# A change to a kernel

A Trainium2 kernel in raw Bass. Each change is traced through the code before it is run; then its result is given, and at the end why.

## The inputs

From the reference program:

~~~python
D_MODEL = 1024
BATCH = 1
SEQ = 512
DEPTH = 1
EPS = 1e-5
GLA_HEADS = 4
GLA_DK = 128
GLA_DV = 256
GLA_RANK = 16
GLA_TAU = 16.0
GLA_CHUNK = 64
GLA_QK_DIM = GLA_HEADS * GLA_DK
GLA_V_DIM = GLA_HEADS * GLA_DV
SSD_DINNER = 2 * D_MODEL
SSD_HEADDIM = 64
SSD_HEADS = SSD_DINNER // SSD_HEADDIM
SSD_GROUPS = 4
SSD_HPG = SSD_HEADS // SSD_GROUPS
SSD_STATE = 128
SSD_CONV = 4
SSD_CONV_PAD = (1, 2)
SSD_CHUNK = 64
SSD_BC_DIM = SSD_GROUPS * SSD_STATE
SSD_CONV_DIM = SSD_DINNER + 2 * SSD_BC_DIM
N_EXPERTS = 32
TOP_K = 4
D_FF = D_MODEL
SWIGLU_LIMIT = 7.0
SWIGLU_ALPHA = 1.702
MOE_BLOCK = 128
IN_WIDTHS = (GLA_QK_DIM, GLA_QK_DIM, GLA_V_DIM, GLA_V_DIM, GLA_RANK, GLA_RANK,
             SSD_DINNER, SSD_CONV_DIM, 2 * SSD_HEADS, D_MODEL, D_MODEL)
D_IN_PROJ = sum(IN_WIDTHS)
kernel_name = 'hybrid_gla_ssd_moe_block'
_drawn_inputs = setup_inputs
def setup_inputs(seed: int = 0) -> dict:
    key = jax.random.key(seed)
    ks = iter(jax.random.split(key, 32))
    nrm = lambda shape, scale: jax.random.normal(next(ks), shape, jnp.float32) * scale
    gain = lambda shape: 1.0 + nrm(shape, 0.02)
    L = DEPTH
    u = jax.random.uniform(next(ks), (2, L, SSD_HEADS), jnp.float32)
    dt0 = jnp.exp(u * (math.log(0.1) - math.log(0.001)) + math.log(0.001))
    dt_bias = dt0 + jnp.log(-jnp.expm1(-dt0))
    a_log = jnp.log(jax.random.uniform(next(ks), (2, L, SSD_HEADS), jnp.float32, 1.0, 16.0))
    return {
        'x': nrm((BATCH, SEQ, D_MODEL), 1.0),
        'norm_mix_g': gain((L, D_MODEL)),
        'w_in': nrm((L, D_MODEL, D_IN_PROJ), D_MODEL ** -0.5),
        'gla_fw2_f': nrm((L, GLA_RANK, GLA_QK_DIM), GLA_RANK ** -0.5),
        'gla_fb_f': nrm((L, GLA_QK_DIM), 0.1),
        'gla_fw2_b': nrm((L, GLA_RANK, GLA_QK_DIM), GLA_RANK ** -0.5),
        'gla_fb_b': nrm((L, GLA_QK_DIM), 0.1),
        'gla_norm_g': gain((L, GLA_DV)),
        'conv_w': nrm((L, SSD_CONV, SSD_CONV_DIM), SSD_CONV ** -0.5),
        'conv_b': nrm((L, SSD_CONV_DIM), 0.02),
        'dt_bias_f': dt_bias[0],
        'dt_bias_b': dt_bias[1],
        'a_log_f': a_log[0],
        'a_log_b': a_log[1],
        'ssd_d': 1.0 + nrm((L, SSD_HEADS), 0.1),
        'ssd_norm_g': gain((L, SSD_DINNER)),
        'w_up_gla': nrm((L, GLA_V_DIM, D_MODEL), GLA_V_DIM ** -0.5),
        'w_up_ssd': nrm((L, SSD_DINNER, D_MODEL), SSD_DINNER ** -0.5),
        'w_out': nrm((L, D_MODEL, D_MODEL), D_MODEL ** -0.5),
        'norm_ffn_g': gain((L, D_MODEL)),
        'w_router': nrm((L, D_MODEL, N_EXPERTS), D_MODEL ** -0.5),
        'b_router': nrm((L, N_EXPERTS), 0.01),
        'w1': nrm((L, N_EXPERTS, D_MODEL, 2 * D_FF), D_MODEL ** -0.5),
        'b1': nrm((L, N_EXPERTS, 2 * D_FF), 0.01),
        'w2': nrm((L, N_EXPERTS, D_FF, D_MODEL), D_FF ** -0.5),
        'b2': nrm((L, N_EXPERTS, D_MODEL), 0.01),
        'norm_final_g': gain((D_MODEL,)),
    }
def setup_inputs(seed=0):
    import zlib
    import numpy as np
    out = dict(_drawn_inputs(seed))
    spreads = {}
    factors = {'gla_norm_g': 2.956, 'b1': 8.0, 'b2': 8.0, 'norm_final_g': 2.845}
    for name, (base, spread) in spreads.items():
        noise = np.random.default_rng([zlib.crc32(name.encode()), seed]).standard_normal(out[name].shape)
        drawn = base * np.exp(spread * noise) if base else spread * noise
        out[name] = jnp.asarray(drawn.astype(out[name].dtype))
    for name, factor in factors.items():
        out[name] = (out[name] * factor).astype(out[name].dtype)
    return out
~~~

## The kernel

This version passes the check below. Parts that the changes do not touch are left out, as marked.

~~~python
import numpy as np
from contextlib import ExitStack
import concourse.bass as bass
from concourse import mybir
F32 = mybir.dt.float32
I32 = mybir.dt.int32
F32R = mybir.dt.float32r
U32 = mybir.dt.uint32
ACT = mybir.ActivationFunctionType
ALU = mybir.AluOpType
AX = mybir.AxisListType
P = 128
SEQ = 512
D = 1024
NT = SEQ // P
NK = D // P
EPS = 1e-5
HEADS, DK, DV, RANK, TAU = 4, 128, 256, 16, 16.0
CH = 64
NCH = SEQ // CH
DIN, HD, SH, GR, NS = 2048, 64, 32, 4, 128
HPG = SH // GR
GW = DIN // GR
TAPS = 4
NCT = (DIN + 2 * GR * NS) // P
# ... lines 26 to 35 left out
NE, TOPK, DFF = 32, 4, 1024
# ... lines 37 to 46 left out
KG = P // CH
R_MIX, R_FFN, R_SSD, R_GLA, R_FBF, R_FBB = 0, 8, 16, 32, 34, 38
N_PAR = 42
N_HEAD = (0, 8, 12, 20)
# ... lines 51 to 54 left out
RAWS, SPLIT = 3, 4
# ... lines 56 to 70 left out
def build(nc, x, norm_mix_g, w_in, fw2_f, fb_f, fw2_b, fb_b, gla_norm_g, conv_w, conv_b, dt_bias_f,
          dt_bias_b, a_log_f, a_log_b, ssd_d, ssd_norm_g, w_up_gla, w_up_ssd, w_out, norm_ffn_g,
          w_router, b_router, w1, b1, w2, b2, norm_final_g, out):
    with ExitStack() as ctx:
# ... lines 75 to 81 left out
        ps = ctx.enter_context(nc.psum_tensor("ps", [P, 8, 512], F32))
        cum_d = nc.dram_tensor("cum_rows", (NT, GR, 2, HPG, P), F32).ap()
# ... lines 84 to 87 left out
        ident = sb("ident", P)
# ... lines 89 to 92 left out
        par = sb("par", N_PAR)
        conv_par = sb("conv_par", (TAPS + 1) * NCT)
        consts = sb("consts", 3 * 64 + SH + NE)
        dtb_bc = consts[:, 0:64]
# ... lines 97 to 99 left out
        stat = sb("stat", 64)
# ... lines 101 to 103 left out
        def at(name, off, cols, dt=F32):
# ... lines 105 to 107 left out
        xh, xl = (a[:, :].rearrange("p (k t) -> p k t", k=NK) for a in (xn_hi, xn_lo))
        raw_t = at("unit_raw", AT_RAW, RAWS * D)
        u_high, u_low = at("unit_high", AT_HI, SPLIT * D, F32R), at("unit_low", AT_LO, SPLIT * D, F32R)
        T = at("temps", AT_T, N_ARENA - AT_T)
# ... lines 112 to 159 left out
        raw_in = [sem(f"raw_in{i}") for i in range(RAWS)]
# ... lines 161 to 163 left out
        pc_taken = sem("pc_taken")
        def load(sp, n):
            if n >= RAWS:
                sp.wait_ge(u_lo, n - RAWS + 1)
            w, col, row = sources[n]
            sp.dma_start(raw(n).rearrange("p (k n) -> p k n", k=NK),
                         w[row:row + D, col:col + P].rearrange("(k p) n -> p k n", p=P)).then_inc(raw_in[n % RAWS], 16)
        def split_high(act, n):
            act.wait_ge(raw_in[n % RAWS], 16 * (n // RAWS + 1))
            if N_OUT <= n < N_OUT + 4:
                act.wait_ge(pc_ready, N_UG)
                dst = w0_hi[:, slot_cols(n)]
            else:
                if n >= N_OUT + 4:
                    act.wait_ge(pc_ready, n - 8 + 1)
                elif n >= SPLIT:
                    act.wait_ge(pc_ready, last_piece(n - SPLIT) + 1)
                dst = u_high[:, slot_cols(n)]
            nc.scalar.activation(dst, raw(n), ACT.Copy).then_inc(u_hi, 1)
        def split_low(v, n):
            v.wait_ge(u_hi, n + 1)
            h, l = (w0_hi, w0_lo) if N_OUT <= n < N_OUT + 4 else (u_high, u_low)
            nc.vector.tensor_tensor(l[:, slot_cols(n)], raw(n), h[:, slot_cols(n)].bitcast(F32), ALU.subtract).then_inc(u_lo, 1)
        def three(dst, still, moving, first=True, last=True):
# ... lines 188 to 191 left out
        def tokens(t):
            return slice(t * P, (t + 1) * P)
        def piece(pe, n):
            pe.wait_ge(u_lo, last_unit(n) + 1)
            if n >= 2:
                pe.wait_ge(pc_taken, n - 1)
            t = pieces[n][2]
            for k in range(NK):
                if quad_of(n) is None:
                    still, moving = (unit_high(n)[:, k, :], unit_low(n)[:, k, :]), (xh[:, k, :], xl[:, k, :])
                else:
                    still, moving = (xh[:, k, tokens(t)], xl[:, k, tokens(t)]), (four(u_high, k), four(u_low, k))
                last = three(ps[:, n % 2, :], still, moving, k == 0, k == NK - 1)
            last.then_inc(pc_ready, 1)
        def piece_take(act, n):
            kind, i, j = pieces[n]
            act.wait_ge(pc_ready, n + 1)
# ... lines 209 to 224 stand in the diff
                op = nc.scalar.activation((z_odd if i % 2 else z_even)[:, j, :], src, ACT.Silu)
            elif kind == "x":
                if i:
                    act.wait_ge(cv_taps, 18 * i)
                op = nc.scalar.activation(x_raw[:, j, 1:1 + SEQ], src, ACT.Copy)
# ... lines 230 to 238 left out
            op.then_inc(pc_taken, 1)
        x_in = [sem(f"x_in{t}") for t in range(NT)]
        par_in = sem("par_in")
        bc_in = sem("bc_in")
        small_in = sem("small_in")
        fw_in = sem("fw_in")
        zeroed = sem("zeroed")
# ... lines 246 to 248 left out
        par_ok = sem("par_ok")
        x_sq = sem("x_sq")
        x_ms = sem("x_ms")
        x_sc = sem("x_sc")
        xT_ps = sem("xT_ps")
        xT_hi = sem("xT_hi")
        xT_lo = sem("xT_lo")
# ... lines 256 to 258 left out
        small_a = sem("small_a")
        dtT_ps = sem("dtT_ps")
        gate_ps = sem("gate_ps")
        gate_a = sem("gate_a")
        gate_z = sem("gate_z")
        gate_ls = sem("gate_ls")
        dta_ok = sem("dta_ok")
        cum_ps = sem("cum_ps")
        cum_v = sem("cum_v")
        scan_ok = sem("scan_ok")
        dt_a = sem("dt_a")
        dt_v = sem("dt_v")
        cumT_out = sem("cumT_out")
        g_diff = sem("g_diff")
        g_exp = sem("g_exp")
        g_dec = sem("g_dec")
        g_qk = sem("g_qk")
# ... lines 276 to 280 left out
        st_ok = sem("st_ok")
        o_ps = sem("o_ps")
# ... lines 283 to 300 left out
        lsB = T[:, 0:4096]
        xw3 = T[:, 0:NT * D].rearrange("p (t d) -> p t d", t=NT)
        after_raws = used[0]
        cumg = take(2 * HEADS * SEQ)
        qk0, r0, v0 = take(2 * SEQ), take(2 * SEQ), take(NT * 2 * DV)
        at_lsA = used[0]
        qk1, r1, v1 = take(2 * SEQ), take(2 * SEQ), take(NT * 2 * DV)
        lsA = T[:, at_lsA:at_lsA + 4096]
        qk_w = [[a[:, 0:SEQ], a[:, SEQ:2 * SEQ]] for a in (qk0, qk1)]
        r_w = [a.rearrange("p (j t) -> p j t", j=2) for a in (r0, r1)]
# ... lines 311 to 313 left out
        QS, KS, QI, KD, OFF = range(5)
        g_e = [[take(SEQ) for _ in range(5)] for _ in range(2)]
# ... lines 316 to 321 left out
        dec = take(2 * NT).rearrange("p (d t) -> p d t", d=2)
# ... lines 323 to 327 left out
        reset = take(SEQ)
        wS3 = T[:, at_ge:at_ge + NK * P].rearrange("p (k n) -> p k n", k=NK)
        ws_raw = T[:, at_ge:at_ge + NK * P]
        ws_high, ws_low = (at(n, AT_T + at_ge + i * D, D, F32R) for i, n in ((1, "ws_high"), (2, "ws_low")))
        junk = T[:, at_ge + 3 * D:at_ge + 4 * D]
        lr_T, fw2 = T[:, at_gd:at_gd + SEQ], T[:, at_gd + SEQ:at_gd + 2 * SEQ]
        dt_T = T[:, at_gd + 2 * SEQ:at_gd + 3 * SEQ]
        par_rows = T[:, at_gd + 3 * SEQ:at_gd + 3 * SEQ + 2 * P]
# ... lines 336 to 343 stand in the diff
        def by_chunk(ap):
            return ap.rearrange("p (c i) -> p c i", i=CH)
        def by_tile(ap):
            return ap.rearrange("p (t i) -> p t i", t=NT)
        def by_half(ap):
            return ap.rearrange("p (t u i) -> p t u i", t=NT, u=KG)
# ... lines 350 to 355 left out
        def takes(act, ns):
            for n in ns:
                piece_take(act, n)
                a = quad_of(n)
                if a is None:
                    split_high(act, n + SPLIT)
                elif n == a + 3:
                    for u in range(4):
                        split_high(act, a + SPLIT + u)
        def gla_pe(pe, h):
# ... lines 366 to 368 left out
            def transposes(d):
                pe.wait_ge(g_qk, h * 12 + 6 * d + 1)
# ... lines 371 to 374 left out
                for t in range(NT):
                    last = nc.tensor.transpose(ps[:, 3, t * P:(t + 1) * P], g_e[d][KD][:, t * P:(t + 1) * P], ident[:])
                last.then_inc(kd_ps, 1)
            transposes(0)
# ... lines 379 to 384 stand in the diff
                    i = slice(c * CH, (c + 1) * CH)
                    nc.tensor.matmul(ps[half_rows(c % KG), 2, to:to + CH], g_e[d][KS][:, i], g_e[d][QS][:, i], start=True, stop=True)
                for t in range(NT):
                    off = by_half(g_e[d][OFF])[:, t]
                    last = nc.tensor.matmul(off_at(d)[:, t, :], off[:, d, :], off[:, 1 - d, :], start=True, stop=True)
            last.then_inc(s_ps, 1)
            for n in at_step["score"]:
                piece(pe, n)
            transposes(1)
            for n in at_step["kd"]:
                piece(pe, n)
            pe.wait_ge(s_sel, h * 5 + 5)
            pe.wait_ge(pc_taken, N_HEAD[h - h % 2] + 6)
            if h:
                pe.wait_ge(o_v, h * 6)
            vs = slice((h % 2) * DV, (h % 2 + 1) * DV)
# ... lines 401 to 408 stand in the diff
                    if s:
                        pe.wait_ge(st_ok, h * 6 + 2 * (s - 1) + d + 1)
                        last = nc.tensor.matmul(o_at(t), g_e[d][QI][:, tokens(t)], g_st[d],
# ... lines 412 to 417 left out
            last.then_inc(o_ps, 1)
            for n in at_step["end"]:
                piece(pe, n)
            pe.wait_ge(o_v, h * 6 + 6)
            for j in range(2):
                for t in range(NT):
                    last = nc.tensor.transpose(ps[:, 3 - j, t * P:(t + 1) * P], o_n[:, t, j * P:(j + 1) * P], ident[:])
                last.then_inc(oT_ps, 1)
        def gla_exps(act, h, d):
# ... lines 427 to 432 stand in the diff
            nc.scalar.activation(g_e[d][KS], g_e[d][QS], ACT.Exp, scale=-1.0 / TAU).then_inc(g_exp, 1)
            act.wait_ge(g_exp, h * 10 + 5 * d + 3)
            nc.scalar.activation(g_e[d][QS], g_e[d][QS], ACT.Exp, scale=1.0 / TAU).then_inc(g_exp, 1)
# ... lines 436 to 445 stand in the diff
                nc.scalar.activation(kd_n[:, d], ps[:, 3, :].rearrange("p (t n) -> p t n", t=NT), ACT.Copy).then_inc(kd_ok, 1)
            keep_kd(0)
            takes(act, at_step["score"])
            keep_kd(1)
            takes(act, at_step["kd"])
            if h == 0:
                dt_exps(act)
            takes(act, at_step[0])
            takes(act, at_step[1])
            act.wait_ge(o_ps, h + 1)
            for t in range(NT):
                if t or h:
                    act.wait_ge(o_sq, h * 5 + t)
                nc.scalar.activation(o_junk, ps[:, 4 + t // 2, (t % 2) * DV:(t % 2 + 1) * DV], ACT.Square,
# ... lines 460 to 465 stand in the diff
                takes(act, at_step["end"][:-1])
                split_high(act, at_step["end"][-1] + SPLIT)
                piece_take(act, at_step["end"][-1])
            if h:
                act.wait_ge(o_out, 32 * h)
# ... lines 471 to 511 stand in the diff
            if h:
                v.wait_ge(s_sel, h * 5)
            nc.vector.copy_predicated(s_m, gmask.bitcast(U32), ps[:, 2, :]).then_inc(s_sel, 1)
            for u in range(KG):
# ... lines 516 to 518 left out
            for u in range(KG):
                rows = half_rows(u)
                both = s_m[rows, :].rearrange("p (d t i) -> p d t i", d=2, t=NT)
                nc.vector.tensor_tensor(s_w[rows, :, rows], both[:, 0], both[:, 1], ALU.add).then_inc(s_sel, 1)
            for n in splits["scan"]:
                split_low(v, n)
            for s in range(NT - 1):
                for d in range(2):
                    t = (s, NT - 1 - s)[d]
                    v.wait_ge(st_ps, h * 6 + 2 * s + d + 1)
                    if s == 0:
                        if h:
                            v.wait_ge(st_ok, h * 6)
                        nc.vector.tensor_copy(g_st[d], ps[:, 6 + d, 0:DV]).then_inc(st_ok, 1)
                    else:
                        v.wait_ge(st_ok, h * 6 + 2 * (s - 1) + d + 1)
                        nc.vector.scalar_tensor_tensor(g_st[d], g_st[d], dec[:, d, t:t + 1], ps[:, 6 + d, 0:DV],
                                                       ALU.mult, ALU.add).then_inc(st_ok, 1)
# ... lines 537 to 541 left out
            if h == 0:
                v.wait_ge(dt_a, 7)
                nc.vector.tensor_tensor(dend_n, dend_n, dt_n, ALU.mult).then_inc(cum_v, 1)
                nc.vector.tensor_tensor(cum_n, cum_n, l_, ALU.subtract).then_inc(cum_v, 1)
                v.wait_ge(cum_v, 6)
                v.wait_ge(cumT_out, 16 * 8)
            v.wait_ge(o_sq, h * 5 + 4)
            nc.vector.tensor_scalar(stat[:, 20:24], stat[:, 16:20], 1.0 / DV, EPS, ALU.mult, ALU.add).then_inc(o_v, 1)
            v.wait_ge(o_sq, h * 5 + 5)
            nc.vector.reciprocal(stat[:, 28:32], stat[:, 24:28]).then_inc(o_v, 1)
            v.wait_ge(o_v, h * 6 + 2)
            for t in range(NT):
                nc.vector.tensor_scalar(o_n[:, t, :], ps[:, 4 + t // 2, (t % 2) * DV:(t % 2 + 1) * DV],
# ... lines 555 to 561 stand in the diff
                    v.wait_ge(o_hi_ok, h * 2)
                    v.wait_ge(o_lo_ok, h * 2)
                nc.vector.scalar_tensor_tensor(oT_w[:, j, :], ps[:, 3 - j, :], par[:, R_GLA + j:R_GLA + j + 1], r_w[h % 2][:, j, :],
# ... lines 565 to 567 left out
            if h == HEADS - 1:
                split_low(v, N_GROUP[1] + 3)
            for j in range(2):
                v.wait_ge(o_hi_ok, h * 2 + j + 1)
                nc.vector.tensor_tensor(o_lo[:, j * SEQ:(j + 1) * SEQ], oT_w[:, j, :], o_hi[:, j * SEQ:(j + 1) * SEQ].bitcast(F32),
                                        ALU.subtract).then_inc(o_lo_ok, 1)
# ... lines 574 to 578 left out
        def dt_exps(act):
            act.wait_ge(cum_v, 3)
            nc.scalar.activation(ecum_n, cum_n, ACT.Exp).then_inc(dt_a, 1)
            nc.scalar.activation(dend_n, s_, ACT.Exp).then_inc(dt_a, 1)
            nc.scalar.activation(etot_n, tot_, ACT.Exp).then_inc(dt_a, 1)
# ... lines 584 to 596 stand in the diff
                load(sp, n)
            sp.dma_start(fw2[0:RANK, :], fw2_f).then_inc(fw_in, 16)
            sp.dma_start(fw2[32:32 + RANK, :], fw2_b).then_inc(fw_in, 16)
# ... lines 600 to 606 stand in the diff
                for g in range(GR):
# ... lines 608 to 614 stand in the diff
                if h == HEADS - 2:
                    sp.wait_ge(cumT_out, 16 * 8)
                    load_cum(sp, 0, 3)
                    load_cum(sp, 0, 2)
                    sp.wait_ge(g_diff, 8 * HEADS)
                    sp.wait_ge(g_exp, 10 * (HEADS - 1) + 6)
                    load_cum(sp, 0, 0)
                    load_cum(sp, 0, 1)
        def gla_gpsimd(pool):
            nc.gpsimd.memset(ones[:], 1.0).then_inc(zeroed, 1)
# ... lines 625 to 631 stand in the diff
                                    pattern=[[1, P]], channel_multiplier=-1).then_inc(masks, 1)
            nc.gpsimd.affine_select(out=high[:], in_=ones[:], compare_op=ALU.is_ge, fill=0.0, base=0,
                                    pattern=[[-1, P]], channel_multiplier=1).then_inc(masks, 1)
# ... lines 635 to 688 stand in the diff
            v.wait_ge(par_T, 1)
# ... lines 690 to 717 stand in the diff
                    to = (2 * h + d) * SEQ
                    nc.vector.tensor_scalar(lsA[:, to:to + SEQ], ps[:, (4, 2)[h % 2] + d, :],
# ... lines 720 to 737 stand in the diff
            nc.vector.scalar_tensor_tensor(dt_n, u_, -1.0, e_, ALU.add, ALU.subtract).then_inc(dt_v, 1)
# ... lines 739 to 744 stand in the diff
            v.wait_ge(dt_v, 7)
            nc.vector.scalar_tensor_tensor(dt_n, z_, 0.0, dt_n, ALU.max, ALU.add).then_inc(dt_v, 1)
# ... lines 747 to 767 stand in the diff
            nc.vector.tensor_copy(tot_, ps[:, 7, 0:256].rearrange("p (t h) -> p t h", t=NT)).then_inc(cum_v, 1)
            v.wait_ge(cum_v, 2)
# ... lines 770 to 777 stand in the diff
            for h in range(HEADS):
                gla_dve(v, h)
        def gla_tensor(pe):
            pe.wait_ge(par_in, 16 * 8)
            pe.wait_ge(masks, 1)
# ... lines 783 to 809 stand in the diff
                    last = nc.tensor.matmul(ps[:, (4, 2)[h % 2] + d, :], fw2[r, h * DK:(h + 1) * DK], lr_T[r, :], start=True, stop=True)
# ... lines 811 to 821 stand in the diff
            for t in range(NT):
                for d, m in ((0, low), (1, high)):
                    c0 = t * 64 + d * SH
                    last = nc.tensor.matmul(ps[:, 6, c0:c0 + SH], m[:], a_[:, t, d * SH:(d + 1) * SH], start=True, stop=True)
            last.then_inc(cum_ps, 1)
# ... lines 827 to 838 stand in the diff
        cv_first = sem("cv_first")
# ... lines 840 to 888 left out
        def head_cols(i, t, g, d):
            first = i * NT * 64 + t * 64 + d * SH + g * HPG
# ... lines 891 to 900 left out
        def ssd_pe(pe, g):
# ... lines 902 to 904 left out
            for i in range(5):
# ... lines 906 to 913 left out
                for c in range(4):
                    src = xcT[:, c, tokens(i)] if i < 4 else xcT[:, 4, tokens(c)]
# ... lines 916 to 935 left out
            for s in range(NT):
                for d in range(2):
                    t = step_tiles(s)[d]
                    if s:
# ... lines 940 to 944 left out
                        nc.tensor.matmul(ps[:, 2 + d, :], xcT[:, 5, tokens(t)], s_st[d], start=True, stop=True).then_inc(in_ps, 1)
# ... lines 946 to 960 left out
        def ssd_act(act, g):
            n0 = next_pieces(g)
            def silu(c):
                act.wait_ge(cv_taps, g * 18 + 3 * c + 3)
                nc.scalar.activation(xcT[:, c, :], xcT[:, c, :], ACT.Silu).then_inc(cv_silu, 1)
            def keep_x(i):
# ... lines 967 to 971 left out
                dst = x_n[:, i, :] if i < 4 else b_n.rearrange("p t n -> p (t n)")
                nc.scalar.activation(dst, ps[:, 2 + i % 2, :], ACT.Copy).then_inc(xn_ok, 1)
# ... lines 974 to 988 left out
            for c in range(CTG):
                if g and c == 4:
                    act.wait_ge(in_ps, g * 6)
                nc.scalar.activation(xcT[:, c, :], x_raw[:, c, 1:1 + SEQ], ACT.Identity, scale=cvp[:, 1, c:c + 1],
                                     bias=cvp[:, TAPS, c:c + 1]).then_inc(cv_first, 1)
# ... lines 994 to 1034 left out
        def load_cum(sp, g, t):
            if g:
                sp.wait_ge(yi_ps, 4 * (g - 1) + t + 1)
            src = cum_d.rearrange("t g d h i -> t (g d h i)")[t:t + 1, g * 2 * HPG * P:(g + 1) * 2 * HPG * P]
# ... lines 1039 to 1082 left out
        def ssd_dve(v, g):
# ... lines 1084 to 1117 left out
            def to_end(s):
                for d in range(2):
# ... lines 1120 to 1124 left out
                    dst = (x_e if s else in_w)[d]
# ... lines 1126 to 1297 left out
        def load_up(sp, it, u, to):
            src = w1.rearrange("e k n -> (e k) n")[bass.ds(it % NE * D + u * P, P), :]
            sp.dma_start(slot(to, 1)[:, 0, :], src).then_inc(exp_w[to], 16)
        def load_down(sp, it, u, to):
            src = w2.rearrange("e k n -> (e k) n")[bass.ds(it % NE * DFF + u * 2 * P, 2 * P), :]
# ... lines 1303 to 1374 left out
        chosen, before, e_all, g_dense = (take_b(NT * NE).rearrange("p (t e) -> p t e", t=NT) for _ in range(4))
# ... lines 1376 to 1686 left out
        def experts_sync(sp):
# ... lines 1688 to 1698 left out
            end = after_last(sp)
# ... lines 1700 to 1706 left out
        def experts_gpsimd(pool):
            for it in range(4):
                gather_pool(pool, it, it % 2)
            end = after_last(pool)
# ... lines 1711 to 2128 left out
~~~

## The check

Each version is built for the chip and then run in the instruction-level simulator with its race detector on. The run must end, and the outputs must be finite and agree with the reference within bounds. A version can fail by a data race, a semaphore race, a deadlock, NaN or inf, wrong values, a read of memory that it has not written, or a refusal by the build. The simulator fills memory that was never written with NaN and refuses most reads of bytes that still belong to an earlier tile.

## Change 1, to the kernel above

~~~diff
--- before.py
+++ after.py
@@ -209,16 +209,20 @@
             src = ps[:, n % 2, :]
             if kind in ("q", "k"):
                 if i == 1 and kind == "q":
-                    act.wait_ge(scan_ok, 4 + 2 * HEADS)
+                    act.wait_ge(scan_ok, 4 + 2)
                 if i >= 2:
                     act.wait_ge(g_qk, 12 * (i - 1))
                 op = nc.scalar.activation(qk_w[i % 2]["qk".index(kind)], src, ACT.Copy, scale=DK ** -0.5 if kind == "q" else 1.0)
             elif kind == "v":
+                if i == 1:
+                    act.wait_ge(scan_ok, 4 + 2 * HEADS)
                 op = nc.scalar.activation(v_w[i][:, j, :], src, ACT.Copy)
             elif kind == "r":
                 if i >= 2:
                     act.wait_ge(oT_ok, 2 * (i - 1))
-                op = nc.scalar.activation(r_w[i % 2][:, j, :], src, ACT.Silu)
+                if i == 1:
+                    act.wait_ge(scan_ok, 4 + 4)
+                op = nc.scalar.activation(r_w[i % 2][:, j, :], src, ACT.Silu if i else ACT.Copy)
             elif kind == "z":
                 if i > 1:
                     act.wait_ge(yz_ok, 4 * (i - 1))
@@ -336,8 +340,9 @@
         z_, e_, u_, r_, l_, a_, tot_, s_ = (T[:, at_o + i * NT * 64:at_o + (i + 1) * NT * 64].rearrange("p (t h) -> p t h", t=NT)
                                             for i in range(8))
         cum_T = T[:, at_o + 8 * NT * 64:at_o + 8 * NT * 64 + SEQ]
+        XT_BANK = (6, 7, 4, 5, 2, 3, 0, 1)
         LAST, MID, EDGE = (P - 1, 0), (CH // 2, CH // 2 - 1), (CH - 1, CH)
-        HEAD_PIECES = ({"start": (8, 9), "score": (), "kd": (), 0: (), 1: (10,), "end": (11,)},
+        HEAD_PIECES = ({"start": (), "score": (6,), "kd": (7,), 0: (8,), 1: (9,), "end": (10, 11)},
                        {"start": (12, 13), "score": (14,), "kd": (15,), 0: (16,), 1: (17,), "end": (18, 19)},
                        {"start": (20, 21), "score": (), "kd": (), 0: (), 1: (22,), "end": (23,)},
                        {"start": (24, 25), "score": (26,), "kd": (27,), 0: (28,), 1: (29,), "end": (30, 31, 32, 33)})
@@ -379,6 +384,8 @@
             pe.wait_ge(g_qk, h * 12 + 12)
             if h:
                 pe.wait_ge(st_ok, h * 6)
+            else:
+                pe.wait_ge(cum_v, 4)
             for d in range(2):
                 for c in range(NCH):
                     to = d * 4 * CH + (c // KG) * CH
@@ -401,8 +408,6 @@
             for t in range(NT):
                 nc.tensor.matmul(o_at(t), s_w[:, t, :], v_w[h // 2][:, t, vs], start=t % 2 == 0, stop=False, skip_group_check=True)
             pe.wait_ge(kd_ok, h * 2 + 2)
-            if h == 0:
-                pe.wait_ge(cum_v, 4)
             for s in range(NT):
                 for d in range(2):
                     t = (s, NT - 1 - s)[d]
@@ -427,6 +432,8 @@
             at_b = h * SEQ + d * HEADS * SEQ
             if h:
                 act.wait_ge(o_ps, h)
+            else:
+                act.wait_ge(scan_ok, 4 + 2)
             nc.scalar.activation(g_e[d][QI], cumg[:, at_b:at_b + SEQ], ACT.Exp, scale=1.0 / TAU).then_inc(g_exp, 1)
             act.wait_ge(g_diff, h * 8 + 4 * d + 4)
             nc.scalar.activation(g_e[d][KD], g_e[d][KD], ACT.Exp, scale=1.0 / TAU).then_inc(g_exp, 1)
@@ -436,10 +443,9 @@
             nc.scalar.activation(g_e[d][OFF], g_e[d][OFF], ACT.Exp, scale=1.0 / TAU).then_inc(g_exp, 1)
         def gla_act(act, h):
             at_step = HEAD_PIECES[h]
-            gla_exps(act, h, 0)
-            gla_exps(act, h, 1)
-            if h == 0:
-                takes(act, (6, 7))
+            if h:
+                gla_exps(act, h, 0)
+                gla_exps(act, h, 1)
             takes(act, at_step["start"])
             def keep_kd(d):
                 act.wait_ge(kd_ps, h * 2 + d + 1)
@@ -460,6 +466,9 @@
                                      accum_out=stat[:, 16 + t:17 + t]).then_inc(o_sq, 1)
             act.wait_ge(o_v, h * 6 + 1)
             nc.scalar.activation(stat[:, 24:28], stat[:, 20:24], ACT.Sqrt).then_inc(o_sq, 1)
+            if h == 0:
+                act.wait_ge(pc_taken, 8)
+                nc.scalar.activation(r0, r0, ACT.Silu).then_inc(gate_a, 1)
             if h < HEADS - 1:
                 takes(act, at_step["end"])
             else:
@@ -471,41 +480,49 @@
             for j in range(2):
                 act.wait_ge(oT_ok, h * 2 + j + 1)
                 nc.scalar.activation(o_hi[:, j * SEQ:(j + 1) * SEQ], oT_w[:, j, :], ACT.Copy).then_inc(o_hi_ok, 1)
-        HEAD_SPLITS = ({"d0": (), "d1": (10, 11), "scan": (12, 13), "loop": (), "after": (14,), "o": (15,)},
+        HEAD_SPLITS = ({"d0": (), "d1": (6, 7), "scan": (8, 9), "loop": (10,), "after": (11, 12, 13), "o": (14, 15)},
                        {"d0": (), "d1": (16, 17), "scan": (), "loop": (), "after": (18, 19), "o": (20, 21)},
                        {"d0": (22,), "d1": (23,), "scan": (24, 25), "loop": (), "after": (26,), "o": (27,)},
                        {"d0": (), "d1": (), "scan": (28,), "loop": (29,), "after": (30, 31), "o": (32, 33, 34, 35, 36)})
+        def gla_differences(v, h, d):
+            at_b = h * SEQ + d * HEADS * SEQ
+            b = cumg[:, at_b:at_b + SEQ]
+            if h:
+                v.wait_ge(o_ps, h)
+            else:
+                v.wait_ge(scan_ok, 4 + 2)
+            last = by_tile(b)[:, :, LAST[d]:LAST[d] + 1].broadcast_to([P, NT, P])
+            nc.vector.tensor_tensor(by_tile(g_e[d][KD]), last, by_tile(b), ALU.subtract).then_inc(g_diff, 1)
+            mid = by_chunk(b)[:, :, MID[d]:MID[d] + 1].broadcast_to([P, NCH, CH])
+            nc.vector.tensor_tensor(by_chunk(g_e[d][QS]), by_chunk(b), mid, ALU.subtract).then_inc(g_diff, 1)
+            edge = by_tile(b)[:, :, EDGE[d]:EDGE[d] + 1].broadcast_to([P, NT, CH])
+            off, b4 = by_half(g_e[d][OFF]), by_half(b)
+            nc.vector.tensor_tensor(off[:, :, d, :], edge, b4[:, :, d, :], ALU.subtract).then_inc(g_diff, 1)
+            nc.vector.tensor_tensor(off[:, :, 1 - d, :], b4[:, :, 1 - d, :], edge, ALU.subtract).then_inc(g_diff, 1)
+        def gla_decayed(v, h, d):
+            v.wait_ge(g_exp, h * 10 + 5 * d + 2)
+            if h:
+                v.wait_ge(st_ok, h * 6)
+            nc.vector.tensor_copy(dec[:, d, :].unsqueeze(2), by_tile(g_e[d][QI])[:, :, LAST[d]:LAST[d] + 1]).then_inc(g_dec, 1)
+            q, k = qk_w[h % 2]
+            nc.vector.tensor_tensor(g_e[d][KD], g_e[d][KD], k, ALU.mult).then_inc(g_qk, 1)
+            v.wait_ge(g_dec, h * 2 + d + 1)
+            nc.vector.tensor_tensor(g_e[d][QI], g_e[d][QI], q, ALU.mult).then_inc(g_qk, 1)
+            v.wait_ge(g_exp, h * 10 + 5 * d + 5)
+            nc.vector.tensor_tensor(g_e[d][KS], g_e[d][KS], k, ALU.mult).then_inc(g_qk, 1)
+            nc.vector.tensor_tensor(g_e[d][QS], g_e[d][QS], q, ALU.mult).then_inc(g_qk, 1)
+            off = by_half(g_e[d][OFF])
+            nc.vector.tensor_tensor(off[:, :, d, :], off[:, :, d, :], by_half(k)[:, :, d, :], ALU.mult).then_inc(g_qk, 1)
+            nc.vector.tensor_tensor(off[:, :, 1 - d, :], off[:, :, 1 - d, :], by_half(q)[:, :, 1 - d, :], ALU.mult).then_inc(g_qk, 1)
         def gla_dve(v, h):
             splits = HEAD_SPLITS[h]
+            if h:
+                gla_differences(v, h, 0)
+                gla_differences(v, h, 1)
+                v.wait_ge(pc_taken, N_HEAD[h] + 2)
             for d in range(2):
-                at_b = h * SEQ + d * HEADS * SEQ
-                b = cumg[:, at_b:at_b + SEQ]
                 if h:
-                    v.wait_ge(o_ps, h)
-                last = by_tile(b)[:, :, LAST[d]:LAST[d] + 1].broadcast_to([P, NT, P])
-                nc.vector.tensor_tensor(by_tile(g_e[d][KD]), last, by_tile(b), ALU.subtract).then_inc(g_diff, 1)
-                mid = by_chunk(b)[:, :, MID[d]:MID[d] + 1].broadcast_to([P, NCH, CH])
-                nc.vector.tensor_tensor(by_chunk(g_e[d][QS]), by_chunk(b), mid, ALU.subtract).then_inc(g_diff, 1)
-                edge = by_tile(b)[:, :, EDGE[d]:EDGE[d] + 1].broadcast_to([P, NT, CH])
-                off, b4 = by_half(g_e[d][OFF]), by_half(b)
-                nc.vector.tensor_tensor(off[:, :, d, :], edge, b4[:, :, d, :], ALU.subtract).then_inc(g_diff, 1)
-                nc.vector.tensor_tensor(off[:, :, 1 - d, :], b4[:, :, 1 - d, :], edge, ALU.subtract).then_inc(g_diff, 1)
-            v.wait_ge(pc_taken, N_HEAD[h] + 2)
-            for d in range(2):
-                v.wait_ge(g_exp, h * 10 + 5 * d + 2)
-                if h:
-                    v.wait_ge(st_ok, h * 6)
-                nc.vector.tensor_copy(dec[:, d, :].unsqueeze(2), by_tile(g_e[d][QI])[:, :, LAST[d]:LAST[d] + 1]).then_inc(g_dec, 1)
-                q, k = qk_w[h % 2]
-                nc.vector.tensor_tensor(g_e[d][KD], g_e[d][KD], k, ALU.mult).then_inc(g_qk, 1)
-                v.wait_ge(g_dec, h * 2 + d + 1)
-                nc.vector.tensor_tensor(g_e[d][QI], g_e[d][QI], q, ALU.mult).then_inc(g_qk, 1)
-                v.wait_ge(g_exp, h * 10 + 5 * d + 5)
-                nc.vector.tensor_tensor(g_e[d][KS], g_e[d][KS], k, ALU.mult).then_inc(g_qk, 1)
-                nc.vector.tensor_tensor(g_e[d][QS], g_e[d][QS], q, ALU.mult).then_inc(g_qk, 1)
-                off = by_half(g_e[d][OFF])
-                nc.vector.tensor_tensor(off[:, :, d, :], off[:, :, d, :], by_half(k)[:, :, d, :], ALU.mult).then_inc(g_qk, 1)
-                nc.vector.tensor_tensor(off[:, :, 1 - d, :], off[:, :, 1 - d, :], by_half(q)[:, :, 1 - d, :], ALU.mult).then_inc(g_qk, 1)
+                    gla_decayed(v, h, d)
                 for n in splits[f"d{d}"]:
                     split_low(v, n)
             v.wait_ge(s_ps, h + 1)
@@ -555,7 +572,10 @@
                                         stat[:, 28 + t:29 + t], None, ALU.mult).then_inc(o_v, 1)
             for n in splits["o"]:
                 split_low(v, n)
-            v.wait_ge(pc_taken, N_HEAD[h] + (8 if h % 2 == 0 else 4))
+            if h:
+                v.wait_ge(pc_taken, N_HEAD[h] + (8 if h % 2 == 0 else 4))
+            else:
+                v.wait_ge(gate_a, 7)
             for j in range(2):
                 v.wait_ge(oT_ps, h * 2 + j + 1)
                 if h:
@@ -584,13 +604,7 @@
         def gla_sync(sp):
             for t in range(NT):
                 sp.dma_start(xw3[:, t, :], x[t * P:(t + 1) * P, :]).then_inc(x_in[t], 16)
-            pr = par_rows
-            for row, src, n in ((R_MIX, norm_mix_g, 8), (R_FFN, norm_ffn_g, 8), (R_SSD, ssd_norm_g, 16),
-                                (R_GLA, gla_norm_g, 2), (R_FBF, fb_f, 4), (R_FBB, fb_b, 4)):
-                sp.dma_start(pr[row:row + n, 0:P], src.rearrange("(n c) -> n c", c=P)).then_inc(par_in, 16)
-            sp.dma_start(pr[0:TAPS * NCT, P:2 * P], conv_w.rearrange("k (n c) -> (k n) c", c=P)).then_inc(par_in, 16)
-            sp.dma_start(pr[TAPS * NCT:(TAPS + 1) * NCT, P:2 * P], conv_b.rearrange("(n c) -> n c", c=P)).then_inc(par_in, 16)
-            sp.wait_ge(zeroed, 4)
+            sp.wait_ge(zeroed, 5)
             for c0, n, dst in ((CLF, RANK, 0), (CLB, RANK, 32), (CDT, 64, 64)):
                 sp.dma_start(wS3[:, :, dst:dst + n], w_in[:, c0:c0 + n].rearrange("(k p) n -> p k n", p=P)).then_inc(small_in, 16)
             for n in range(RAWS):
@@ -600,7 +614,7 @@
             for dst, src in ((dtb_bc[:, 0:SH], dt_bias_f), (dtb_bc[:, SH:64], dt_bias_b), (neg_a[:, 0:SH], a_log_f),
                              (neg_a[:, SH:64], a_log_b), (d_bc, ssd_d), (br_bc, b_router)):
                 sp.dma_start(dst, src.rearrange("(a n) -> a n", a=1).broadcast_to([P, src.shape[0]])).then_inc(bc_in, 16)
-            for n in range(RAWS, 11):
+            for n in range(RAWS, 9):
                 load(sp, n)
             sp.wait_ge(cum_v, 4)
             for d in range(2):
@@ -608,7 +622,7 @@
                     r0 = d * SH + g * HPG
                     sp.dma_start(cum_d[:, g, d, :, :].rearrange("t h i -> h t i"),
                                  cum_T[r0:r0 + HPG, :].rearrange("h (t i) -> h t i", t=NT)).then_inc(cumT_out, 16)
-            for h, first, end in ((0, 11, 19), (1, 19, 25), (2, 25, 31), (3, 31, 38)):
+            for h, first, end in ((0, 9, 19), (1, 19, 25), (2, 25, 31), (3, 31, 38)):
                 for n in range(first, end):
                     load(sp, n)
                 store_o(sp, h)
@@ -625,7 +639,8 @@
             nc.gpsimd.memset(ident[:], 0.0).then_inc(zeroed, 1)
             nc.gpsimd.memset(reset, 1.0).then_inc(zeroed, 1)
             nc.gpsimd.memset(wS3[:, :, 0:64], 0.0).then_inc(zeroed, 1)
-            pool.wait_ge(zeroed, 4)
+            nc.gpsimd.memset(stat[:, 62:63], EPS).then_inc(zeroed, 1)
+            pool.wait_ge(zeroed, 5)
             nc.gpsimd.affine_select(out=ident[:], in_=ident[:], compare_op=ALU.not_equal, fill=1.0, base=0,
                                     pattern=[[-1, P]], channel_multiplier=1).then_inc(masks, 1)
             nc.gpsimd.affine_select(out=low[:], in_=ones[:], compare_op=ALU.is_ge, fill=0.0, base=0,
@@ -635,54 +650,62 @@
             nc.gpsimd.affine_select(out=below[:], in_=ones[:], compare_op=ALU.is_ge, fill=0.0, base=-1,
                                     pattern=[[1, P]], channel_multiplier=-1).then_inc(masks, 1)
             nc.gpsimd.memset(reset.rearrange("p (t i) -> p t i", t=NT)[:, :, 0:1], 0.0).then_inc(masks, 1)
+        def half(b):
+            return slice(b * 4 * SEQ, (b + 1) * 4 * SEQ)
         def gla_scalar(act):
+            pr = par_rows
+            for row, src, n in ((R_MIX, norm_mix_g, 8), (R_FFN, norm_ffn_g, 8), (R_SSD, ssd_norm_g, 16),
+                                (R_GLA, gla_norm_g, 2), (R_FBF, fb_f, 4), (R_FBB, fb_b, 4)):
+                act.dma_start(pr[row:row + n, 0:P], src.rearrange("(n c) -> n c", c=P)).then_inc(par_in, 16)
+            act.dma_start(pr[0:TAPS * NCT, P:2 * P], conv_w.rearrange("k (n c) -> (k n) c", c=P)).then_inc(par_in, 16)
+            act.dma_start(pr[TAPS * NCT:(TAPS + 1) * NCT, P:2 * P], conv_b.rearrange("(n c) -> n c", c=P)).then_inc(par_in, 16)
+            act.wait_ge(zeroed, 5)
+            nc.scalar.activation(stat[:, 63:64], stat[:, 62:63], ACT.Sqrt).then_inc(x_sq, 1)
             for t in range(NT):
                 act.wait_ge(x_in[t], 16)
-                if t:
-                    act.wait_ge(x_sq, t)
+                act.wait_ge(x_sq, 2 * t + 1)
                 nc.scalar.activation(junk, xw3[:, t, :], ACT.Square, accum_out=stat[:, t:t + 1]).then_inc(x_sq, 1)
-            act.wait_ge(x_ms, 1)
-            nc.scalar.activation(stat[:, 8:8 + NT], stat[:, 4:4 + NT], ACT.Sqrt).then_inc(x_sq, 1)
+                act.wait_ge(x_sq, 2 * t + 2)
+                nc.scalar.activation(stat[:, 8 + t:9 + t], stat[:, t:t + 1], ACT.Sqrt, scale=1.0 / D, bias=stat[:, 62:63]).then_inc(x_sq, 1)
             act.wait_ge(small_in, 48)
-            act.wait_ge(zeroed, 4)
             nc.scalar.activation(ws_high[:, :], ws_raw, ACT.Copy).then_inc(ws_hi, 1)
-            split_high(act, 0)
-            split_high(act, 1)
             act.wait_ge(par_ok, 2)
             for c in range(NK):
                 act.wait_ge(xT_ps, c + 1)
-                nc.scalar.activation(xh[:, c, :], ps[:, 2 + c % 2, :], ACT.Copy, scale=par[:, R_MIX + c:R_MIX + c + 1]).then_inc(xT_hi, 1)
-            split_high(act, 2)
+                nc.scalar.activation(xh[:, c, :], ps[:, XT_BANK[c], :], ACT.Copy, scale=par[:, R_MIX + c:R_MIX + c + 1]).then_inc(xT_hi, 1)
+            split_high(act, 0)
             act.wait_ge(small_ps, 1)
             nc.scalar.activation(lr_T[0:48, :], ps[0:48, 6, :], ACT.Copy).then_inc(small_a, 1)
             nc.scalar.activation(dt_T[64:128, :], ps[64:128, 6, :], ACT.Copy).then_inc(small_a, 1)
-            split_high(act, 3)
-            takes(act, (0,))
-            for b in range(2):
-                half = slice(b * 4 * SEQ, (b + 1) * 4 * SEQ)
-                act.wait_ge(gate_z, 4 * (b + 1))
-                nc.scalar.activation(lsB[:, half], lsA[:, half], ACT.Abs).then_inc(gate_a, 1)
-                if b == 0:
-                    takes(act, (1,))
+            split_high(act, 1)
+            split_high(act, 2)
+            act.wait_ge(gate_z, 4)
+            nc.scalar.activation(lsB[:, half(0)], lsA[:, half(0)], ACT.Abs).then_inc(gate_a, 1)
+            act.wait_ge(gate_a, 1)
+            nc.scalar.activation(lsB[:, half(0)], lsB[:, half(0)], ACT.Exp, scale=-1.0).then_inc(gate_a, 1)
             act.wait_ge(bc_in, 16 * 6)
             nc.scalar.activation(neg_a, neg_a, ACT.Exp).then_inc(dt_a, 1)
             act.wait_ge(dt_v, 2)
             nc.scalar.activation(e_, e_, ACT.Exp, scale=-1.0).then_inc(dt_a, 1)
-            for b in range(2):
-                half = slice(b * 4 * SEQ, (b + 1) * 4 * SEQ)
-                act.wait_ge(gate_a, b + 1)
-                nc.scalar.activation(lsB[:, half], lsB[:, half], ACT.Exp, scale=-1.0).then_inc(gate_a, 1)
-            takes(act, (2,))
+            split_high(act, 3)
+            takes(act, (0,))
+            act.wait_ge(gate_a, 2)
+            nc.scalar.activation(lsB[:, half(0)], lsB[:, half(0)], ACT.Ln, bias=1.0).then_inc(gate_a, 1)
             act.wait_ge(dt_v, 3)
             nc.scalar.activation(l_, u_, ACT.Ln).then_inc(dt_a, 1)
-            for b in range(2):
-                half = slice(b * 4 * SEQ, (b + 1) * 4 * SEQ)
-                act.wait_ge(gate_a, 2 + b + 1)
-                nc.scalar.activation(lsB[:, half], lsB[:, half], ACT.Ln, bias=1.0).then_inc(gate_a, 1)
-            takes(act, (3,))
+            takes(act, (1,))
+            act.wait_ge(gate_z, 8)
+            nc.scalar.activation(lsB[:, half(1)], lsA[:, half(1)], ACT.Abs).then_inc(gate_a, 1)
+            gla_exps(act, 0, 0)
+            gla_exps(act, 0, 1)
+            act.wait_ge(gate_a, 4)
+            nc.scalar.activation(lsB[:, half(1)], lsB[:, half(1)], ACT.Exp, scale=-1.0).then_inc(gate_a, 1)
+            takes(act, (2,))
+            act.wait_ge(gate_a, 5)
+            nc.scalar.activation(lsB[:, half(1)], lsB[:, half(1)], ACT.Ln, bias=1.0).then_inc(gate_a, 1)
             act.wait_ge(dt_v, 9)
             nc.scalar.activation(l_, r_, ACT.Ln).then_inc(dt_a, 1)
-            takes(act, (4, 5))
+            takes(act, (3, 4, 5))
             for h in range(HEADS):
                 gla_act(act, h)
         def gla_vector(v):
@@ -690,28 +713,18 @@
             nc.vector.tensor_copy(par[:, :], ps[:, 4, 0:N_PAR]).then_inc(par_ok, 1)
             v.wait_ge(par_T, 2)
             nc.vector.tensor_copy(conv_par[:, :], ps[:, 5, 0:(TAPS + 1) * NCT]).then_inc(par_ok, 1)
-            v.wait_ge(x_sq, NT)
-            nc.vector.tensor_scalar(stat[:, 4:4 + NT], stat[:, 0:NT], 1.0 / D, EPS, ALU.mult, ALU.add).then_inc(x_ms, 1)
-            v.wait_ge(x_sq, NT + 1)
-            nc.vector.reciprocal(stat[:, 12:12 + NT], stat[:, 8:8 + NT]).then_inc(x_ms, 1)
-            v.wait_ge(x_ms, 2)
-            for t in range(NT):
+            for t in range(NT):
+                v.wait_ge(x_sq, 2 * t + 3)
+                nc.vector.reciprocal(stat[:, 12 + t:13 + t], stat[:, 8 + t:9 + t]).then_inc(x_ms, 1)
+                v.wait_ge(x_ms, t + 1)
                 nc.vector.tensor_scalar(xw3[:, t, :], xw3[:, t, :], stat[:, 12 + t:13 + t], None, ALU.mult).then_inc(x_sc, 1)
             v.wait_ge(ws_hi, 1)
             nc.vector.tensor_tensor(ws_low[:, :], ws_raw, ws_high[:, :].bitcast(F32), ALU.subtract).then_inc(ws_lo, 1)
             for c in range(NK):
                 v.wait_ge(xT_hi, c + 1)
-                nc.vector.scalar_tensor_tensor(xl[:, c, :], ps[:, 2 + c % 2, :], par[:, R_MIX + c:R_MIX + c + 1], xh[:, c, :].bitcast(F32),
+                nc.vector.scalar_tensor_tensor(xl[:, c, :], ps[:, XT_BANK[c], :], par[:, R_MIX + c:R_MIX + c + 1], xh[:, c, :].bitcast(F32),
                                                ALU.mult, ALU.subtract).then_inc(xT_lo, 1)
             split_low(v, 0)
-            split_low(v, 1)
-            split_low(v, 2)
-            v.wait_ge(dtT_ps, 1)
-            v.wait_ge(bc_in, 16 * 6)
-            dt_raw = ps[:, 7, 0:256].rearrange("p (t h) -> p t h", t=NT)
-            nc.vector.tensor_tensor(z_, dt_raw, dtb_bc.unsqueeze(1).broadcast_to([P, NT, 64]), ALU.add).then_inc(dt_v, 1)
-            v.wait_ge(dt_v, 1)
-            nc.vector.scalar_tensor_tensor(e_, z_, -1.0, z_, ALU.mult, ALU.max).then_inc(dt_v, 1)
             def gate_in(h):
                 v.wait_ge(gate_ps, h + 1)
                 for d in range(2):
@@ -720,18 +733,24 @@
                                             par[:, R_FBF + 4 * d + h:R_FBF + 4 * d + h + 1], None, ALU.add).then_inc(gate_z, 1)
             gate_in(0)
             gate_in(1)
-            split_low(v, 3)
-            split_low(v, 4)
-            gate_in(2)
-            gate_in(3)
+            split_low(v, 1)
+            split_low(v, 2)
             v.wait_ge(masks, 5)
-            for half in range(KG):
-                q = slice(half * CH, (half + 1) * CH)
+            for half_ in range(KG):
+                q = slice(half_ * CH, (half_ + 1) * CH)
                 for d, m in ((0, low), (1, high)):
                     nc.vector.tensor_copy(gmask[q, :].rearrange("p (d t i) -> p d t i", d=2, t=NT)[:, d],
                                           m[q, q].unsqueeze(1).broadcast_to([CH, NT, CH])).then_inc(scan_ok, 1)
             nc.vector.memset(s_m, 0.0).then_inc(pads, 1)
-            split_low(v, 5)
+            v.wait_ge(dtT_ps, 1)
+            v.wait_ge(bc_in, 16 * 6)
+            dt_raw = ps[:, 7, 0:256].rearrange("p (t h) -> p t h", t=NT)
+            nc.vector.tensor_tensor(z_, dt_raw, dtb_bc.unsqueeze(1).broadcast_to([P, NT, 64]), ALU.add).then_inc(dt_v, 1)
+            v.wait_ge(dt_v, 1)
+            nc.vector.scalar_tensor_tensor(e_, z_, -1.0, z_, ALU.mult, ALU.max).then_inc(dt_v, 1)
+            gate_in(2)
+            gate_in(3)
+            split_low(v, 3)
             v.wait_ge(dt_a, 2)
             nc.vector.tensor_scalar(u_, e_, 1.0, None, ALU.add).then_inc(dt_v, 1)
             v.wait_ge(dt_v, 3)
@@ -739,6 +758,24 @@
             nc.vector.reciprocal(r_, u_).then_inc(dt_v, 1)
             v.wait_ge(dt_v, 5)
             nc.vector.tensor_tensor(dt_n, dt_n, r_, ALU.mult).then_inc(dt_v, 1)
+            def log_sigmoid(b):
+                v.wait_ge(gate_a, 3 * b + 3)
+                nc.vector.scalar_tensor_tensor(lsA[:, half(b)], lsA[:, half(b)], 0.0, lsB[:, half(b)], ALU.min, ALU.subtract).then_inc(gate_ls, 1)
+                v.wait_ge(gate_ls, b + 1)
+            def scans(h):
+                for d in range(2):
+                    to = (2 * h + d) * SEQ
+                    at_b = h * SEQ + d * HEADS * SEQ
+                    src, dst = lsA[:, to:to + SEQ], cumg[:, at_b:at_b + SEQ]
+                    if d:
+                        src, dst = src[:, ::-1], dst[:, ::-1]
+                    nc.vector.tensor_tensor_scan(dst, reset, src, 0.0, ALU.mult, ALU.add).then_inc(scan_ok, 1)
+            split_low(v, 4)
+            log_sigmoid(0)
+            scans(0)
+            split_low(v, 5)
+            gla_differences(v, 0, 0)
+            gla_differences(v, 0, 1)
             v.wait_ge(dt_v, 6)
             v.wait_ge(dt_a, 3)
             nc.vector.tensor_tensor(dt_n, l_, dt_n, ALU.subtract).then_inc(dt_v, 1)
@@ -747,21 +784,10 @@
             v.wait_ge(dt_v, 8)
             nc.vector.scalar_tensor_tensor(a_, dt_n, -1.0, neg_a.unsqueeze(1).broadcast_to([P, NT, 64]), ALU.mult, ALU.mult).then_inc(dta_ok, 1)
             nc.vector.tensor_scalar(r_, dt_n, LEAST, None, ALU.max).then_inc(dt_v, 1)
-            for b in range(2):
-                half = slice(b * 4 * SEQ, (b + 1) * 4 * SEQ)
-                v.wait_ge(gate_a, 4 + b + 1)
-                nc.vector.scalar_tensor_tensor(lsA[:, half], lsA[:, half], 0.0, lsB[:, half], ALU.min, ALU.subtract).then_inc(gate_ls, 1)
-                v.wait_ge(gate_ls, b + 1)
-                for h in (2 * b, 2 * b + 1):
-                    for d in range(2):
-                        to = (2 * h + d) * SEQ
-                        at_b = h * SEQ + d * HEADS * SEQ
-                        src, dst = lsA[:, to:to + SEQ], cumg[:, at_b:at_b + SEQ]
-                        if d:
-                            src, dst = src[:, ::-1], dst[:, ::-1]
-                        nc.vector.tensor_tensor_scan(dst, reset, src, 0.0, ALU.mult, ALU.add).then_inc(scan_ok, 1)
-            split_low(v, 6)
-            split_low(v, 7)
+            v.wait_ge(pc_taken, 2)
+            gla_decayed(v, 0, 0)
+            gla_decayed(v, 0, 1)
+            scans(1)
             v.wait_ge(cum_ps, 1)
             nc.vector.tensor_copy(cum_n, ps[:, 6, 0:256].rearrange("p (t h) -> p t h", t=NT)).then_inc(cum_v, 1)
             v.wait_ge(cum_ps, 2)
@@ -770,8 +796,9 @@
             nc.vector.tensor_tensor(s_, tot_, cum_n, ALU.subtract).then_inc(cum_v, 1)
             v.wait_ge(cum_ps, 3)
             nc.vector.tensor_copy(cum_T[0:64, :], ps[0:64, 6, :]).then_inc(cum_v, 1)
-            split_low(v, 8)
-            split_low(v, 9)
+            log_sigmoid(1)
+            scans(2)
+            scans(3)
             nc.vector.memset(x_raw[:, :, 0:1], 0.0).then_inc(pads, 1)
             nc.vector.memset(x_raw[:, :, 1 + SEQ:WID], 0.0).then_inc(pads, 1)
             v.wait_ge(pads, 3)
@@ -783,27 +810,23 @@
             nc.tensor.transpose(ps[:, 4, 0:N_PAR], par_rows[0:N_PAR, 0:P], ident[0:N_PAR, 0:N_PAR]).then_inc(par_T, 1)
             nr = (TAPS + 1) * NCT
             nc.tensor.transpose(ps[:, 5, 0:nr], par_rows[0:nr, P:2 * P], ident[0:nr, 0:nr]).then_inc(par_T, 1)
-            for c in range(NK):
-                if c >= 2:
-                    pe.wait_ge(xT_lo, c - 1)
-                for t in range(NT):
-                    if c == 0:
-                        pe.wait_ge(x_sc, t + 1)
-                    last = nc.tensor.transpose(ps[:, 2 + c % 2, t * P:(t + 1) * P], xw3[:, t, c * P:(c + 1) * P], ident[:])
-                last.then_inc(xT_ps, 1)
+            for t in range(NT):
+                pe.wait_ge(x_sc, t + 1)
+                if t == 0:
+                    pe.wait_ge(par_ok, 2)
+                for c in range(NK):
+                    last = nc.tensor.transpose(ps[:, XT_BANK[c], tokens(t)], xw3[:, t, c * P:(c + 1) * P], ident[:])
+                    if t == NT - 1:
+                        last.then_inc(xT_ps, 1)
             pe.wait_ge(ws_lo, 1)
             for k in range(NK):
                 pe.wait_ge(xT_lo, k + 1)
                 sh, sl = (a[:, k * P:(k + 1) * P] for a in (ws_high, ws_low))
                 last = three(ps[:, 6, :], (sh, sl), (xh[:, k, :], xl[:, k, :]), k == 0, k == NK - 1)
             last.then_inc(small_ps, 1)
-            piece(pe, 0)
-            pe.wait_ge(small_a, 2)
-            for t in range(NT):
-                last = nc.tensor.transpose(ps[:, 7, t * 64:(t + 1) * 64], dt_T[64:128, t * P:(t + 1) * P], ident[64:128, 64:128])
-            last.then_inc(dtT_ps, 1)
+            pe.wait_ge(xT_lo, NK)
+            pe.wait_ge(small_a, 1)
             pe.wait_ge(fw_in, 32)
-            pe.wait_ge(par_ok, 2)
             def gate_mm(h):
                 for d in range(2):
                     r = slice(32 * d, 32 * d + RANK)
@@ -811,11 +834,15 @@
                 last.then_inc(gate_ps, 1)
             gate_mm(0)
             gate_mm(1)
-            piece(pe, 1)
+            piece(pe, 0)
+            pe.wait_ge(small_a, 2)
+            for t in range(NT):
+                last = nc.tensor.transpose(ps[:, 7, t * 64:(t + 1) * 64], dt_T[64:128, t * P:(t + 1) * P], ident[64:128, 64:128])
+            last.then_inc(dtT_ps, 1)
             for h in (2, 3):
                 pe.wait_ge(gate_z, 2 * (h - 1))
                 gate_mm(h)
-            for n in range(2, 6):
+            for n in range(1, 4):
                 piece(pe, n)
             pe.wait_ge(dta_ok, 1)
             pe.wait_ge(dt_v, 1)
@@ -827,12 +854,12 @@
             for t in range(NT):
                 last = nc.tensor.matmul(ps[:, 7, t * 64:(t + 1) * 64], ones[:], a_[:, t, :], start=True, stop=True)
             last.then_inc(cum_ps, 1)
-            piece(pe, 6)
+            piece(pe, 4)
             pe.wait_ge(cum_v, 1)
             for t in range(NT):
                 last = nc.tensor.transpose(ps[0:64, 6, t * P:(t + 1) * P], cum_n[:, t, :], ident[:])
             last.then_inc(cum_ps, 1)
-            piece(pe, 7)
+            piece(pe, 5)
             for h in range(HEADS):
                 gla_pe(pe, h)
         cv_par = sem("cv_par")
~~~

### Trace

1. Diff in order, no judgement.
 - `piece_take`: q1 waits `scan_ok` 6, v1 waits 12, r1 waits 8; r0 is kept by Copy.
 - `XT_BANK` is new; `HEAD_PIECES[0]` now holds pieces 6 to 11.
 - `gla_pe`: `cum_v` 4 moves ahead of the head 0 scores.
 - `gla_exps`: head 0 waits `scan_ok` 6. `gla_act`: head 0 exps move out, and `r0` gets a late Silu with `gate_a` 7.
 - `HEAD_SPLITS[0]` changes; `gla_differences` and `gla_decayed` are split out; the head 0 output waits `gate_a` 7.
 - `gla_sync`: parameter loads move to ACT; the loads are cut at 9. `gla_gpsimd`: `stat[:,62:63]`, `zeroed` 5.
 - `gla_scalar`, `gla_vector`, `gla_tensor`: reordered, with a per-tile norm and all eight PSUM banks for the x transposes.

2. Norm. The warm-up Sqrt brings `x_sq` to 1. Tile t waits `2 * t + 1`, its Square makes 2t+2, its Sqrt 2t+3. For t=0: 1, 2, 3; t=1: 3, 4, 5; t=3: 7, 8, 9. DVE waits `2 * t + 3`, then `x_ms` t+1, before scaling `xw3`. All `x_sq` increments come from ACT. Is column 62 written before it is the bias? Pool's memset is the fifth `zeroed` increment and ACT waits 5. `Sqrt(scale=1.0/D, bias=eps)` equals the old mean plus EPS. Closed.

3. x transposes. Banks 4 and 5 held the parameter transposes; `pe.wait_ge(par_ok, 2)` at t == 0 covers both DVE copies. `xT_ps` rises only at t=3, once per c, so ACT reading bank 6 at count 1 meets PE on bank 7 onward. DVE reads bank `XT_BANK[c]` after `xT_hi` c+1, while ACT has gone to another bank. The small matmul overwrites bank 6 after `xT_lo` 1, whose DVE read follows ACT's. Gates use banks 4, 5, 2, 3 after `xT_lo` 8. Piece 0 on bank 0 and the dt transposes on bank 7 follow that wait. The Trainium skill (PSUM) makes two engines on one bank and quadrant an error; these waits keep them apart.

4. lsA reuse. `lsA` covers `qk1` (0 to 1023), `r1` (1024 to 2047) and `v1` (2048 to 4095). Head h sits at `(2 * h + d) * SEQ`: head 0 in qk1, head 1 in r1, heads 2 and 3 in v1. Four mask copies come first, so `scan_ok` 6, 8 and 12 mark heads 0, 1 and all. The three new thresholds match exactly. ACT's own Abs reads precede on ACT, and DVE's `gate_ls` update depends on them through `gate_a`.

5. lsB. Counts for half 0: Abs 1, Exp 2, Ln 3; half 1: 4, 5, 6. `log_sigmoid(b)` waits `3 * b + 3`. Does an early head 0 scan harm lsB half 1? The old code also scanned heads 0 and 1, both directions, before half 1's lsB was read, so cumg at those columns cannot lie in it. `g_e` is taken after `cumg`, but the allocator's start is not printed.

6. Head 0 exps early. DVE writes KD, QS, OFF after scan 6; ACT writes QI after `scan_ok` 6, KD after `g_diff` 4, QS after `g_exp` 3. Five increments per d, as `gla_decayed` expects (2, 5, 7, 10). `g_e` overlays wS3, ws_high, ws_low and junk; PE's small matmuls end before `small_ps`, ACT waits that, and DVE reached `gate_ps` through it. Reads of q and k follow `v.wait_ge(pc_taken, 2)`.

7. Deadlock, start. DVE's `split_low(3)` needs `u_hi` 4, after ACT's `dt_v` 2, which DVE issues earlier. `split_low(4)` needs takes(0): piece 0 done, no later DVE work. `split_low(5)` needs takes(1); PE reaches piece 1 after `gate_z` 4, issued already. ACT's `dt_v` 3 precedes `split_low(4)`; `gate_z` 8 is issued before DVE's `split_low(3)`. PE's `dta_ok` needs `dt_a` 3, which ACT gives right after Ln half 0. DVE's decays need exps that follow takes(1). No cycle.

8. Deadlock, loads. Loads 3 to 8 need `u_lo` up to 6, given by `split_low(5)`. Then sp waits `cum_v` 4: PE needs piece 4, `u_lo` 6 and `pc_taken` 3, all available. Load 9 needs `u_lo` 7, from `split_low(6)` in "d1", whose `u_hi` 7 comes in takes(5). takes(5) splits unit 9 after that. Piece 6 needs `pc_taken` 5; `s_ps` is signalled before it. takes(7) splits 11, load 11 needs `u_lo` 9 from "scan", which waits `s_ps`, `s_sel` and `u_hi` 9 and 10, both from takes(5). takes(8) and takes(9) split 12 and 13; load 13 needs `u_lo` 11 from "loop". "after" (11, 12, 13) needs `u_hi` 14, done by takes(9). "o" (14, 15) needs takes(10, 11), and load 15 needs `u_lo` 13. Load 18 needs 16, given by "o". The lines placing "loop" and "after" are left out; their old order suffices.

9. r0. Pieces 6 and 7 are copied raw; ACT waits `pc_taken` 8, then Silu in place, `gate_a` 7. DVE waits 7 before reading `r_w[0]`. For i=2 the direct Silu stays. `r0` in `gla_sync` is local to that function. Closed.

10. Head 0 PSUM. `cum_v` 4 now precedes scores and the `off_at` products, so banks 6 and 7 have been copied out wherever `off_at` lies. `transposes(0)` uses bank 3 after `g_qk` 1, itself after DVE's `gate_in(3)`.

11. Moved memset. `memset(s_m, 0.0)` and the `gmask` copies now come before the `dtT_ps` wait and before `gate_in(2)`. Could they overlay `lr_T`, `fw2` or `dt_T` at `at_gd`, which PE still reads for the dt transposes and for heads 2 and 3? In the old order those reads were finished. The lines defining `s_m`, `gmask` and `at_gd` are left out, so this stays an unresolved risk, not a finding.

12. Parameter rows. ACT issues eight DMAs onto `par_in`; PE still waits 128. No earlier printed writer of `par_rows` exists, and plain DMA from ACT is allowed.

13. Weighing. Counts, banks and the load chain all close on printed lines. The riskiest new access is the early reuse of `qk1` under `scan_ok` 6, closed by the `lsA` arithmetic in step 4; the hidden placement of `s_m` is the remaining doubt, which would show as a data race. The forecast is a pass.

Verdict before the run: it passes the check (chance of passing: 70 in 100).

### Result

The version passed the check. It also gave the right result on a Trainium2 chip.

## Why change 1 passed

A near version failed with a data race:

~~~text
RaceCondition: Single-core race (core 0)
WRITE(temps_64) without proper synchronization with prior op READ(temps_64) which is Activation instruction #44, but this WRITE is only synchronized with Activation instructions through #39.
Prior Instruction I-6188 : ACT Activation out=[dt.float32@temps_64_set+18968:[[31344, 128], [1, 512]]] in=[dt.float32@temps_64_set+5144:[[31344, 128], [1, 512]], 0, 0.0625, 0] func=ActivationFunctionType.Exp  update:S[g_exp]++1
[cut]
~~~

From that version to this one:

~~~diff
--- before.py
+++ after.py
@@ -433,4 +433,6 @@
             if h:
                 act.wait_ge(o_ps, h)
+            else:
+                act.wait_ge(scan_ok, 4 + 2)
             nc.scalar.activation(g_e[d][QI], cumg[:, at_b:at_b + SEQ], ACT.Exp, scale=1.0 / TAU).then_inc(g_exp, 1)
             act.wait_ge(g_diff, h * 8 + 4 * d + 4)
~~~

The easiest place to break is the first `ACT.Exp` of head 0. `gla_exps(act, 0, 0)` now runs in `gla_scalar`, straight after the second `ACT.Abs`, and reads `cumg`, which `scans(0)` writes on the vector engine. Two lines order the pair: `act.wait_ge(scan_ok, 4 + 2)` in `gla_exps`, and the four `gmask` copies plus head 0's two scans that bring `scan_ok` to 6.

The near version lacked that wait. Its message names an Exp with scale 0.0625 and `g_exp`, Activation instruction #44, with the write ordered only through #39. The printed ACT order fits: #39 is the Ln of `half(0)`, the `gate_a` 3 that `log_sigmoid(0)` waits for; then come `l_`, `takes(1)` with two instructions, `Abs` of `half(1)`, and the Exp at #44. The unnamed write is therefore likely the forward scan in `scans(0)`. The later KD Exp, and all of d = 1, sit behind `g_diff` 4, so only this first read was bare.

Before the change no such wait was printed, but `takes(act, (4, 5))` ended in `split_high` of unit 9, whose load needs `u_lo` 7, and `split_low(v, 6)` stood after all the scans. The move lost that chain. The deciding rule, a cross-engine dependency needs a wait, is the Trainium skill's; the message shows it enforced.

The trace in hindsight. Step 6 closed the decisive place with `scan_ok` 6, though it spoke of ACT writing QI and did not say that the same instruction reads `cumg`, the access that the near version raced on. Step 13 ranked the `qk1` reuse higher; its wait is right, 4 + 2 = 6, but the near run shows the Exp read as the place that broke.

Recounted and holding: `x_sq` 9 at t=3, load 8 needing `u_lo` 6, load 18 needing 16, `gate_a` 7.

Step 11 stayed open over left-out lines defining `s_m`, `gmask` and `at_gd`; the pass settles it. Steps 5 and 8 leaned on earlier ordering for the unprinted allocator start and the place of "loop" and "after"; the pass settles those too.

To carry over. When a block moves earlier on one engine, find the indirect chain that used to order its first read behind the other engine's write, and check that an explicit wait with the right count replaces it.
